# A change to a kernel

A Trainium2 kernel in raw Bass. Each change is traced through the code before it is run; then its result is given, and at the end why.

## The inputs

From the reference program:

~~~python
D_MODEL = 1024
BATCH = 1
SEQ = 512
DEPTH = 2
N_MIXERS = 2
N_A = (DEPTH + 1) // 2
N_B = DEPTH // 2
A_HEADS = 16
A_KV_HEADS = 4
A_GROUP = A_HEADS // A_KV_HEADS
A_HEAD_DIM = 64
A_QKV = A_HEADS * A_HEAD_DIM + 2 * A_KV_HEADS * A_HEAD_DIM
WINDOW = 128
BLK = 128
B_HEADS = 16
Q_LORA = 384
KV_LORA = 256
NOPE_DIM = 64
ROPE_DIM = 32
V_DIM = 64
B_IN = Q_LORA + KV_LORA + ROPE_DIM
ROPE_THETA = 10000.0
D_FF = int(math.ceil(8 * D_MODEL / 3 / 256) * 256)
EPS = 1e-6
NEG = -1e30
kernel_name = "hybrid_swa_sink_alibi_mla_swiglu_encoder"
_drawn_inputs = setup_inputs
def setup_inputs(seed: int = 0) -> dict:
    key = jax.random.key(seed)
    ks = jax.random.split(key, 20)
    def w(k, shape, fan_in):
        return jax.random.normal(k, shape, jnp.float32) * (fan_in ** -0.5)
    def gain(k, shape):
        return 1.0 + 0.02 * jax.random.normal(k, shape, jnp.float32)
    x = jax.random.normal(ks[0], (BATCH, SEQ, D_MODEL), jnp.float32)
    offset = jax.random.randint(ks[1], (BATCH, 1), 0, 1024, dtype=jnp.int32)
    positions = offset + jnp.arange(SEQ, dtype=jnp.int32)[None, :]
    return {
        "x": x,
        "positions": positions,
        "norm_mix": gain(ks[2], (DEPTH, D_MODEL)),
        "norm_ffn": gain(ks[3], (DEPTH, D_MODEL)),
        "a_w_qkv": w(ks[4], (N_A, D_MODEL, A_QKV), D_MODEL),
        "a_sink": 0.5 * jax.random.normal(ks[5], (N_A, A_HEADS), jnp.float32),
        "a_w_o": w(ks[6], (N_A, A_HEADS * A_HEAD_DIM, D_MODEL), A_HEADS * A_HEAD_DIM),
        "b_w_in": w(ks[7], (N_B, D_MODEL, B_IN), D_MODEL),
        "b_g_q": gain(ks[8], (N_B, Q_LORA)),
        "b_g_kv": gain(ks[9], (N_B, KV_LORA)),
        "b_w_uq": w(ks[10], (N_B, Q_LORA, B_HEADS * (NOPE_DIM + ROPE_DIM)), Q_LORA),
        "b_w_ukv": w(ks[11], (N_B, KV_LORA, B_HEADS * (NOPE_DIM + V_DIM)), KV_LORA),
        "b_w_o": w(ks[12], (N_B, B_HEADS * V_DIM, D_MODEL), B_HEADS * V_DIM),
        "ffn_w_gu": w(ks[13], (DEPTH, D_MODEL, 2 * D_FF), D_MODEL),
        "ffn_w_down": w(ks[14], (DEPTH, D_FF, D_MODEL), D_FF),
        "final_norm": gain(ks[15], (D_MODEL,)),
    }
def setup_inputs(seed=0):
    import zlib
    import numpy as np
    out = dict(_drawn_inputs(seed))
    spreads = {}
    factors = {'norm_mix': 5.948,
     'norm_ffn': 2.866,
     'a_sink': 5.193,
     'b_g_q': 8.0,
     'b_g_kv': 8.0,
     'final_norm': 2.86}
    for name, (base, spread) in spreads.items():
        noise = np.random.default_rng([zlib.crc32(name.encode()), seed]).standard_normal(out[name].shape)
        drawn = base * np.exp(spread * noise) if base else spread * noise
        out[name] = __import__('jax').numpy.asarray(drawn.astype(out[name].dtype))
    for name, factor in factors.items():
        out[name] = (out[name] * factor).astype(out[name].dtype)
    return out
~~~

## The kernel

This version passes the check below. Parts that the changes do not touch are left out, as marked.

~~~python
from contextlib import ExitStack
import numpy as np
import concourse.bass as bass
from concourse import mybir
F32 = mybir.dt.float32
F32R = mybir.dt.float32r
I32 = mybir.dt.int32
ALU = mybir.AluOpType
ACT = mybir.ActivationFunctionType
AX_X = mybir.AxisListType.X
P = 128
D = 1024
KD = D // P
T = 512
NT = T // P
HEADS = 16
GROUPS = 4
HG = HEADS // GROUPS
HD = 64
WINDOW = 128
QL, KVL, ROPE, NOPE = 384, 256, 32, 64
# ... lines 22 to 28 left out
SLOT = HALF * P
# ... lines 30 to 38 left out
W_COLS = KD * P
# ... lines 40 to 53 left out
A_SCORE_BANKS = (0, 1, 2, 7)
# ... lines 55 to 78 left out
def two_pi_parts():
    rest, parts = 2.0 * np.pi, []
    for _ in range(4):
        m, e = np.frexp(rest)
        part = float(np.ldexp(np.floor(m * 2048.0), int(e) - 11))
# ... lines 84 to 86 left out
def build(nc, x, positions, norm_mix, norm_ffn, a_w_qkv, a_sink, a_w_o, b_w_in, b_g_q, b_g_kv,
          b_w_uq, b_w_ukv, b_w_o, ffn_w_gu, ffn_w_down, final_norm, out):
    ctx = ExitStack()
    with ctx:
# ... lines 91 to 97 left out
            t, place["at"] = tile_at(name, shape, dtype, place["at"])
            return t
        def region(start, specs):
            tiles, at = [], start
            for name, shape, dtype in specs:
                t, at = tile_at(name, shape, dtype, at)
                tiles.append(t)
            return tiles
        h = tile("h", [P, KD, T])
        x_hi = tile("x_hi", [P, KD, T], F32R)
        x_lo = tile("x_lo", [P, KD, T], F32R)
# ... lines 109 to 112 left out
        scratch = place["at"]
        place["at"] += scratch_size
        w_raw = [tile(f"w_raw{s}", [P, SLOT]) for s in range(2)]
        w_hi = [tile(f"w_hi{s}", [P, SLOT], F32R) for s in range(2)]
        w_lo = [tile(f"w_lo{s}", [P, SLOT], F32R) for s in range(2)]
        ident = tile("ident", [P, P])
        ones = tile("ones", [P, 2])
        rs_t = tile("rs_t", [P, T])
        rs_n = tile("rs_n", [P, 8])
        ms_n = tile("ms_n", [P, 3, 8])
        gains = tile("gains", [P, 4, KD, 1])
        g_q = tile("g_q", [P, QL // P])
        g_kv = tile("g_kv", [P, KVL // P])
        minus_sink = tile("minus_sink", [P, HEADS])
        q_gain = tile("q_gain", [P, HEADS // 2])
        sink_in = tile("sink_in", [P, HEADS])
        stat = tile("stat", [P, 3, 8])
        sums_n = tile("sums_n", [P, 8])
        lat_stat = tile("lat_stat", [P, 4, 8])
        q_scale = tile("q_scale", [P, NT])
        cos_n = tile("cos_n", [P, NT, ROPE])
# ... lines 134 to 139 stand in the diff
            region(scratch, [
                ("q_tmp", [P, 2, T], F32), ("aq_hi", [P, 2, 2, T], F32R), ("aq_lo", [P, 2, 2, T], F32R),
                ("ks_hi", [P, 2, T], F32R), ("ks_lo", [P, 2, T], F32R),
                ("kx_hi", [P, 2, T], F32R), ("kx_lo", [P, 2, T], F32R),
                ("s_a", [P, 2, HG, SA], F32),
                ("apt_hi", [P, 2, 3, T], F32R), ("apt_lo", [P, 2, 3, T], F32R),
                ("av", [P, NT, GROUPS, 2 * HD], F32R), ("oa_tmp", [P, 2 * P], F32), ("oa_sum", [P, 2 * P], F32),
                ("spare_hi", [P, W_COLS], F32R), ("spare_lo", [P, W_COLS], F32R)])
        near = [tile_at(f"near{qb}", [P, 3 * P], F32, scratch + scratch_size + qb * 4 * SLOT + 4 * W_COLS)[0]
                for qb in range(NT)]
        (k_f,) = region(scratch + 36 * 1024, [("k_f", [P, 2, T], F32)])
        q_raw0, q_raw1, q_hi0, q_hi1, q_lo0, q_lo1 = region(scratch + 49184, [
# ... lines 152 to 154 left out
        q01_raw, q01_hi, q01_lo = (q_raw0, q_raw1), (q_hi0, q_hi1), (q_lo0, q_lo1)
        pos_k, pos_q, dist_i = region(ot_start + 16 * 1024, [
            ("pos_k", [P, T], I32), ("pos_q", [P, NT], I32), ("dist_i", [P, NT, 3 * P], I32)])
# ... lines 158 to 167 left out
        bq_hi, bq_lo, bk_hi, bk_lo = region(x_start, [
            ("bq_hi", [P, HG, T], F32R), ("bq_lo", [P, HG, T], F32R),
            ("bk_hi", [P, HG, T], F32R), ("bk_lo", [P, HG, T], F32R)])
        cq_hi, cq_lo, ckv_hi, ckv_lo, q_n, bv, o_tmp, o_sum, s_b, bpt_hi, bpt_lo, rope_a = region(scratch, [
            ("cq_hi", [P, QL // P, T], F32R), ("cq_lo", [P, QL // P, T], F32R),
            ("ckv_hi", [P, KVL // P, T], F32R), ("ckv_lo", [P, KVL // P, T], F32R),
            ("q_n", [P, NT, HG * QK], F32),
            ("bv", [P, NT, HG, 2 * HD], F32R), ("o_tmp", [P, T], F32), ("o_sum", [P, T], F32),
            ("s_b", [P, 2, HG, T], F32),
            ("bpt_hi", [P, 2, NT, T], F32R), ("bpt_lo", [P, 2, NT, T], F32R),
            ("rope_a", [P, T], F32)])
        krope_t = ss1
        rope_b = rs_t
        lat, lat_sq = region(scratch + 54 * 1024, [("lat", [P, NT, B_IN], F32), ("lat_sq", [P, QL], F32)])
        banks = [ctx.enter_context(nc.psum_tensor(f"bank{i}", [P, T], F32)) for i in range(8)]
        lat_banks = [banks[b] for b in (0, 1, 2, 3, 4, 5, 2, 5)]
        first_q_banks = [banks[b] for b in (0, 6, 7, 1)]
        def sem(name):
# ... lines 186 to 191 stand in the diff
        oa_read = sem("oa_read")
        oa_rounded = sem("oa_rounded")
        q01_in = [sem("q0_in"), sem("q1_in")]
        q01_hi_ready = sem("q01_hi_ready")
        q01_ready = sem("q01_ready")
        q01_used = sem("q01_used")
        k_f_ready = sem("k_f_ready")
        k_hi_half = sem("k_hi_half")
        k_lo_half = sem("k_lo_half")
# ... lines 201 to 208 left out
        w_ready = sem("w_ready")
        w_used = sem("w_used")
# ... lines 211 to 220 left out
        pt_done = sem("pt_done")
        pt_hi_ready = sem("pt_hi_ready")
        pt_free = sem("pt_free")
        s_done = sem("s_done")
        o_done = sem("o_done")
        o_hi_ready = sem("o_hi_ready")
        o_free = sem("o_free")
        o_read = sem("o_read")
        o_rounded = sem("o_rounded")
# ... lines 230 to 235 stand in the diff
        ss_ready = sem("ss_ready")
        st_done = sem("st_done")
        ms_ready = sem("ms_ready")
        rms_n = sem("rms_n")
        rs_step = sem("rs_step")
        rs_n_ready = sem("rs_n_ready")
# ... lines 242 to 280 left out
        def f(ap):
            return ap.bitcast(F32)
        third_block = {C_WOA: (spare_hi[:], spare_lo[:]),
                       C_WOB: tuple(t[:].rearrange("p k t -> p (k t)")[:, 0:W_COLS] for t in (cq_hi, cq_lo))}
        def raw_part(s, cols, kv):
            w = w_raw[s][:, 0:cols]
            return w if not kv else w.rearrange("p (b c d) -> p b c d", c=2, d=HD)
        def split_part(w, s, cols, kv):
            w = w[s][:, 0:cols]
            return w if not kv else w.rearrange("p (c b d) -> p b c d", c=2, d=HD)
# ... lines 291 to 296 left out
        K_ORDER = [6, 7, 4, 5, 0, 1, 2, 3]
        LAST = KD - 1
        T_HALVES = (slice(0, T // 2), slice(T // 2, T))
        OUT_HALVES = (slice(0, D // 2), slice(D // 2, D))
        LAST_BANKS, LAST_TURNS = (7, 6), (4, 2)
        late_sums = (banks[0][:, 0:4], banks[1][:, 0:4])
        K_HALVES = ((slice(W_COLS // 2, W_COLS), slice(0, W_COLS // 2)),
# ... lines 304 to 310 stand in the diff
        norms = [
            Norm(0, 0, None, None, (None, None), sums_n[:], O_NORM0),
            Norm(1, 2, proj_free, U_WOA, later, banks[4][:, 0:8], O_NORM1),
            Norm(2, 1, proj_free, U_DOWN0, later, banks[0][:, 0:8], None),
            Norm(3, 3, proj_free, U_WOB, later, banks[4][:, 0:8], O_NORM3),
            Norm(4, None, proj_free, U_DOWN1, later, banks[5][:, 0:8], None)]
        qkv_v = a_w_qkv[0].rearrange("(k p) (j n) -> p k j n", p=P, n=P)
        v_v = a_w_qkv[0].rearrange("(k p) n -> p k n", p=P)
# ... lines 319 to 323 left out
        ukv_v = b_w_ukv[0].rearrange("(k p) (g n) -> p k g n", p=P, n=HG * 2 * HD)
        block = ctx.enter_context(nc.Block())
        @block.sync
        def _(sp):
            def load(c2, s, src, cols):
                if not (isinstance(c2, int) and c2 == 0):
                    wait(sp, w_ready, 2 * c2 + s - 1)
# ... lines 331 to 344 stand in the diff
            with nc.allow_non_contiguous_dma(reason="positions by partition"):
                sp.dma_start(pos_q[:], positions[0].rearrange("(t p) -> p t", p=P)).then_inc(near_in, 16)
            sp.dma_start(sink_in[:], a_sink[0].partition_broadcast(P)).then_inc(near_in, 16)
            for s in range(2):
                load(C_V // 2, s, v_v[:, 4 * s:4 * s + 4, (HEADS + GROUPS) * HD:], GROUPS * HD)
            for i, g in enumerate((norm_mix[1], norm_ffn[0], norm_ffn[1])):
                load_gain(i + 1, g, small_in)
            with nc.allow_non_contiguous_dma(reason="gains by partition"):
                sp.dma_start(g_q[:], b_g_q[0].rearrange("(k p) -> p k", p=P)).then_inc(small_in, 16)
                sp.dma_start(g_kv[:], b_g_kv[0].rearrange("(k p) -> p k", p=P)).then_inc(small_in, 16)
            sp.wait_ge(ks_ready, 2)
            for src, dst in ((ks_hi, kx_hi), (ks_lo, kx_lo)):
                for half in range(2):
                    there, here = slice((1 - half) * HD, (2 - half) * HD), slice(half * HD, (half + 1) * HD)
                    sp.dma_start(f(dst[there, :, :]), f(src[here, :, :])).then_inc(kx_in, 16)
            for g in range(1, GROUPS):
                for s in range(2):
                    load(C_Q // 2 + g - 1, s, qkv_v[:, :, 2 * g + s, :], P)
# ... lines 363 to 377 left out
            sp.wait_ge(w_used, C_WOA + 1)
            with nc.allow_non_contiguous_dma(reason="positions by partition"):
                sp.dma_start(pos_r[:], positions[0].rearrange("(t p) -> p t", p=P)).then_inc(pos_in, 16)
# ... lines 381 to 387 left out
            sp.wait_ge(w_used, C_WOB + 1)
# ... lines 389 to 392 left out
            for t in range(2):
                sp.wait_ge(out_ready[t], 1)
                sp.dma_start(ov[:, t, :], out_n[:, t, :]).then_inc(out_sent, 16)
            for piece, cols in enumerate(OUT_HALVES):
                for t in (2, 3):
                    sp.wait_ge(out_ready[t % 2], 2 + piece)
                    sp.dma_start(ov[:, t, cols], out_n[:, t, cols]).then_inc(out_sent, 16)
            sp.wait_ge(out_sent, 16 * (2 + 4))
        @block.gpsimd
        def _(pool):
            def w_split_hi(c2, s, cols, kv=False):
                wait(pool, w_in[s], 16 * c2 + 16)
                if not (isinstance(c2, int) and c2 == 0):
                    wait(pool, w_used, 2 * c2 + s - 1)
# ... lines 407 to 417 left out
            pool.memset(sums_n[:], 1.0).then_inc(ss_ready, KD)
            pool.memset(ident[:], 0.0).then_inc(pool_consts, 1)
            pool.wait_ge(pool_consts, 1)
            pool.affine_select(out=ident[:], in_=ident[:], compare_op=ALU.not_equal, fill=1.0, base=0,
                               pattern=[[-1, P]], channel_multiplier=1).then_inc(pool_consts, 1)
            for s in range(2):
                pool.wait_ge(w_in[s], 16)
# ... lines 425 to 431 stand in the diff
                k0, nk = A_KB[qb]
                pool.tensor_tensor(dist_i[:, qb, 0:nk * P], pos_k[:, k0 * P:(k0 + nk) * P],
                                   pos_q[:, qb:qb + 1].to_broadcast([P, nk * P]), ALU.subtract).then_inc(near_p, 1)
            for s in range(2):
                w_split_hi(C_V // 2, s, 4 * GROUPS * HD)
# ... lines 437 to 454 left out
            def a_w_lo(c2, s):
                pool.wait_ge(w_hi_ready, 2 * c2 + s + 1)
                pool.wait_ge(w_ready, 2 * c2 + s)
                pool.tensor_tensor(w_lo[s][:, 0:W_COLS], w_raw[s][:, 0:W_COLS], f(w_hi[s][:, 0:W_COLS]), ALU.subtract)                     .then_inc(w_ready, 1)
# ... lines 459 to 467 left out
            def a_o_split(b):
# ... lines 469 to 472 left out
                pool.tensor_tensor(ot_lo_q[:, b // NT, :, b % NT, :], oa_sum_q, f(hi), ALU.subtract).then_inc(o_free, 1)
            def third_hi(c0):
# ... lines 475 to 477 left out
                if c0 == C_WOA:
                    pool.wait_ge(w_used, C_Q + 1)
# ... lines 480 to 542 left out
            def ffn_half(layer, half, n, next_cols):
                c2 = ((C_FFN0, C_FFN1)[layer] + half * C_HALF) // 2
                j0 = (2 * layer + half) * HALF
                def hidden(j, cols, first=False, second=False):
# ... lines 547 to 554 left out
                    pool.tensor_tensor(gate_s[:], gate_s[:], rs_t[:], ALU.mult).then_inc(silu_rs_ready, 1)
# ... lines 556 to 614 left out
            for hd in (2, 3):
                pool.wait_ge(krope_pool, hd - 1)
                pool.tensor_tensor(bk_lo[NOPE:QK, hd, :], krope_t[NOPE:QK, :], f(bk_hi[NOPE:QK, hd, :]),
                                   ALU.subtract).then_inc(krope_pool, 1)
# ... lines 619 to 628 left out
            def o_split(pair):
# ... lines 630 to 632 left out
                pool.tensor_tensor(ot_lo[:, pair, :], o_sum[:], f(ot_hi[:, pair, :]), ALU.subtract).then_inc(o_free, 1)
            def b_w_rest(g, s):
# ... lines 635 to 638 left out
                pool.wait_ge(w_ready, 2 * c2 + s)
                pool.tensor_tensor(split_part(w_lo, s, cols, kv), raw_part(s, cols, kv), f(split_part(w_hi, s, cols, kv)),
                                   ALU.subtract).then_inc(w_ready, 1)
# ... lines 642 to 707 left out
            pool.wait_ge(w_ready, C_WOB + 2)
            pool.tensor_tensor(lo, w_raw[0][:, 0:W_COLS], f(hi), ALU.subtract).then_inc(w_ready, 1)
            wo_phase(norms[3], C_WOB)
            ffn_half(1, 0, None, W_COLS)
            ffn_half(1, 1, norms[4], 0)
        @block.scalar
        def _(act):
            def split_x(n, m, b, src=None):
                src = h[:, m, :] if src is None else src
                wait(act, n.block_sem, n.block_base + m + 1)
                if n.gain is not None:
                    act.activation(x_hi[:, m, :], src, ACT.Copy, scale=gains[:, n.gain, m, :]) \
                        .then_inc(x_hi_ready, 1)
                if n.number or not isinstance(m, int):
                    wait(act, ss_ready, n.base + m - 1)
                act.activation(n.sq[:, b, :], src, ACT.Square).then_inc(sq_ready, 1)
# ... lines 724 to 765 stand in the diff
            act.activation(lat_stat[:, 0, 0:1], ones[:, 0:1], ACT.Exp)
            for m in range(2):
                act.wait_ge(k_f_ready, m + 1)
                act.activation(ks_hi[:, m, :], k_f[:, m, :], ACT.Copy).then_inc(kp_hi_ready, GROUPS)
            def a_q_hi(m):
                act.wait_ge(q_tmp_ready, m + 1)
                if m >= 4:
                    act.wait_ge(s_done, 16 * (m // 2 - 1))
                act.activation(aq_hi[:, m // 2 % 2, m % 2, :], q_tmp[:, m % 2, :], ACT.Copy).then_inc(q_hi_ready, 1)
            def a_v_hi(t):
                if t < NT - 1:
                    act.wait_ge(v_done, t + 1)
                else:
                    act.wait_ge(w_used, C_V + 2)
                bank = banks[6 - t % 2][:, t // 2 * GROUPS * HD:(t // 2 + 1) * GROUPS * HD]
                act.activation(av[:, t, :, 0:HD], bank.rearrange("p (g d) -> p g d", g=GROUPS), ACT.Copy,
                               scale=rs_n[:, 2 * t:2 * t + 1]).then_inc(v_hi_ready, 1)
# ... lines 783 to 790 left out
            def a_pt_hi(b, i):
                unit = a_unit(b, i)
                act.wait_ge(pt_done, unit + 1)
                if i == 0 and b >= 2:
                    act.wait_ge(o_done, b - 1)
                act.activation(apt_hi[:, b % 2, i, :], banks[3 + unit % 2][:], ACT.Copy).then_inc(pt_hi_ready, 1)
            def a_w_hi(c2, s):
                act.wait_ge(w_in[s], 16 * c2 + 16)
                act.wait_ge(w_used, 2 * c2 + s - 1)
                act.wait_ge(w_hi_ready, 2 * c2 + s)
                act.activation(w_hi[s][:, 0:W_COLS], w_raw[s][:, 0:W_COLS], ACT.Copy).then_inc(w_hi_ready, 1)
            def a_o_shift(b):
# ... lines 803 to 806 left out
                act.activation(oa_tmp[HD:P, :], banks[5][0:HD, 2 * P:4 * P], ACT.Copy).then_inc(o_hi_ready, 1)
            oa_sum_q = oa_sum[:].rearrange("p (a q) -> p a q", a=2)
            def a_o_hi(b):
                act.wait_ge(oa_read, b + 1)
                act.activation(ot_hi_q[:, b // NT, :, b % NT, :], oa_sum_q, ACT.Copy).then_inc(oa_rounded, 1)
# ... lines 812 to 882 left out
            def ffn_half(layer, half, n):
                u0 = (U_FFN0, U_FFN1)[layer] + half * C_HALF
                j0 = (2 * layer + half) * HALF
                def hidden(j, gates):
# ... lines 887 to 889 left out
                    act.activation(f_hi[:, j, :], hid[:], ACT.Copy).then_inc(f_hi_ready, 1)
# ... lines 891 to 900 left out
            act.activation(half_sin[:], ang[:], ACT.Sin, scale=0.5).then_inc(tab_a, 1)
            act.activation(sin_n[:, :, 16:32], ang[:], ACT.Sin).then_inc(tab_a, 1)
            ffn_half(0, 1, norms[2])
            def lat_copy(t):
                if t < NT - 1:
                    act.wait_ge(lat_done, t + 1)
                else:
                    act.wait_ge(w_used, C_LAT + 4)
                act.activation(lat[:, t, 0:QL], banks[2 * t][:, 0:QL], ACT.Copy).then_inc(lat_q_ready, 1)
            def lat_square(t):
# ... lines 911 to 913 left out
                act.activation(lat_sq[:], lat[:, t, 0:QL], ACT.Square, scale=QL ** -0.5,
                               accum_out=lat_stat[:, 0, t:t + 1]).then_inc(lsq_ready, 1)
            def b_pt_hi(unit, src, dst, scale):
                wait(act, pt_done, unit + 1)
                act.activation(dst, src, ACT.Copy, scale=scale).then_inc(pt_hi_ready, 1)
# ... lines 919 to 934 left out
            act.activation(lat_stat[:, 1, :], lat_stat[:, 0, :], ACT.Sqrt).then_inc(lrms_ready, 1)
# ... lines 936 to 938 left out
            def b_q_out(g, t):
                if t == 0 and g:
                    act.wait_ge(pt_done, T_B + B_Q[g - 1][3] + 1)
                u = B_PROJ_Q[g][t]
                act.wait_ge(proj_done, u + 1)
                src = banks[6 + u % 2] if g else first_q_banks[t]
                act.activation(q_n[:, t, :], src[:, 0:HG * QK], ACT.Copy,
                               scale=q_scale[:, t:t + 1]).then_inc(q_out_ready, 1)
# ... lines 947 to 952 left out
            def b_q_hi(g, hd):
                u = T_B + B_Q[g][hd]
                act.wait_ge(pt_done, u + 1)
                act.activation(bq_hi[0:QK, hd, :], banks[3 + u % 2][0:QK, :], ACT.Copy).then_inc(pt_hi_ready, 1)
# ... lines 957 to 971 left out
            act.activation(krope_t[NOPE:QK, :], banks[0][0:ROPE, :], ACT.Copy).then_inc(krope_copied, 1)
            b_q_out(0, NT - 1)
            act.wait_ge(krope_copied, 1)
            act.activation(bk_hi[NOPE:QK, 0, :], krope_t[NOPE:QK, :], ACT.Copy).then_inc(krope_hi, 1)
            def krope_copy(hd):
                act.activation(bk_hi[NOPE:QK, hd, :], krope_t[NOPE:QK, :], ACT.Copy).then_inc(krope_hi, 1)
            def expo(hd, qb):
                u = HG * hd + qb
                if hd >= 2 and qb == 0:
                    act.wait_ge(pt_done, T_B + B_T[hd - 2][3] + 1)
# ... lines 982 to 984 left out
            def pt_hi(hd, i):
                u = T_B + B_T[hd][i]
                act.wait_ge(pt_done, u + 1)
                act.activation(bpt_hi[:, hd % 2, i, :], banks[3 + u % 2][:], ACT.Copy).then_inc(pt_hi_ready, 1)
            def o_shift(hd):
# ... lines 990 to 993 left out
                act.activation(o_tmp[here, :], banks[5][there, :], ACT.Copy).then_inc(o_hi_ready, 1)
            def o_hi(pair):
                act.wait_ge(o_read, 2 * pair + 2)
                act.activation(ot_hi[:, pair, :], o_sum[:], ACT.Copy).then_inc(o_rounded, 1)
# ... lines 998 to 1123 left out
            for half in range(2):
                cols = T_HALVES[half]
                act.wait_ge(proj_free, U_DOWN1 + LAST + half + 1)
                act.wait_ge(ss_ready, norms[4].base + LAST - 1)
                act.activation(norms[4].sq[:, 1, cols], h_fin[:, 1, cols], ACT.Square).then_inc(sq_ready, 1)
# ... lines 1129 to 1138 left out
        def _(pe):
            def product(o, lh, ll, rh, rl, start, stop, mark=False):
                first = pe.matmul(o, ll, rh, start=start, stop=False)
                if mark:
                    first.then_inc(w_used, 1)
# ... lines 1144 to 1147 left out
            def project(c2, s, unit, unit_base, src_hi, src_lo, blocks=KD, ready=None):
                pe.wait_ge(w_ready, 2 * c2 + s + 1)
# ... lines 1150 to 1157 left out
                last.then_inc(w_used, 1)
            def wo_part(c0, u0, s, ks, mark=False):
                if ks[0] == 0:
                    pe.wait_ge(w_ready, c0 + s + 1)
                    pe.wait_ge(proj_free, u0 + s - 1)
                if ks[-1] < KD - 1:
                    pe.wait_ge(o_free, O_B + ks[-1] + 1)
                for k in ks:
                    wh, wl = w_block(s, P, k)
                    last = product(banks[6 + s][:], wh, wl, ot_hi[:, k, :], ot_lo[:, k, :], k == 0, k == KD - 1,
                                   mark and k == ks[0])
                if ks[-1] == KD - 1:
                    last.then_inc(w_used, 1)
# ... lines 1171 to 1176 left out
            def spread(n):
                pe.wait_ge(rs_n_ready, n.number + 1)
                if n.o_index:
                    pe.wait_ge(o_free, n.o_index)
                for t in range(NT):
                    last = pe.transpose(banks[5][:, t * P:(t + 1) * P],
# ... lines 1183 to 1244 stand in the diff
                    pe.wait_ge(proj_free, 1)
                if t == 1:
                    pe.wait_ge(o_free, O_NORM0 + 1)
                if t >= 2:
                    pe.wait_ge(v_ready, t - 1)
                cols = GROUPS * HD
                for k in range(KD):
                    if t == 0 and k % 4 == 0:
                        pe.wait_ge(w_ready, C_V + k // 4 + 1)
                    wh, wl = w_block(k // 4, cols, k % 4)
                    at = slice(t * P, (t + 1) * P)
                    last = product(banks[6 - t % 2][:, t // 2 * cols:(t // 2 + 1) * cols], x_hi[:, k, at], x_lo[:, k, at],
# ... lines 1257 to 1259 left out
                else:
                    last.then_inc(w_used, 2)
            def a_scores(b, i):
                g, n = divmod(b, NT)
                k0, nk = a_keys(b)
                if b == 0:
# ... lines 1266 to 1272 stand in the diff
                    pe.wait_ge(q_ready, 2 * g + i + 1)
                for k_low, q_low in ((False, True), (True, False), (False, False)):
                    for odd in range(2):
                        rows = slice(odd * HD, (odd + 1) * HD)
                        q = (aq_lo if q_low else aq_hi)[rows, g % 2, i, n * P:(n + 1) * P]
                        here = odd == g % 2
                        kt = (ks_lo if here else kx_lo) if k_low else (ks_hi if here else kx_hi)
                        ins = pe.matmul(banks[A_SCORE_BANKS[2 * i + odd]][:, 0:nk * P], q,
                                        kt[rows, g // 2, k0 * P:(k0 + nk) * P],
                                        start=q_low, stop=not (k_low or q_low))
                        if not (k_low or q_low):
                            ins.then_inc(s_done, 1)
            def a_turn(b, i):
# ... lines 1286 to 1295 left out
                last.then_inc(pt_done, 1)
# ... lines 1297 to 1310 left out
            def a_q_step(m, k):
                c = C_Q + m - 2
                if k == 0:
                    pe.wait_ge(w_ready, c + 1)
# ... lines 1315 to 1322 left out
                if k == KD - 1:
                    last.then_inc(w_used, 1)
            def a_wo_step(m, k):
                if k == 0:
                    pe.wait_ge(w_ready, C_WOA + m + 1)
                    if m == 0:
                        pe.wait_ge(q_tmp_ready, HEADS // 2)
# ... lines 1330 to 1404 left out
            def wo_phase(c0, u0, o_count, early):
# ... lines 1406 to 1410 left out
                pe.wait_ge(w_ready, c0 + 3)
# ... lines 1412 to 1416 left out
                third(range(early, KD)).then_inc(w_used, 1)
# ... lines 1418 to 1421 left out
            def ffn_half(layer, half, n, fin=None):
# ... lines 1423 to 1425 left out
                if n is not None:
                    def part(c, bank, blocks):
                        if blocks[0] == 0:
                            pe.wait_ge(w_ready, 2 * c2 + c + 1)
                            pe.wait_ge(proj_free, u0 if bank >= 6 else u0 - 1)
                        for k in blocks:
                            pe.wait_ge(x_ready, n.base + k + 1)
# ... lines 1433 to 1438 left out
                    part(0, 0, [KD - 1]).then_inc(w_used, 1)
                    sum_partitions(n)
                    part(1, 1, [KD - 3, KD - 2, KD - 1]).then_inc(w_used, 1)
                    part(2, 6, range(KD // 2))
                    spread(n)
                    part(2, 6, range(KD // 2, KD)).then_inc(w_used, 1)
                    part(3, 7, range(KD)).then_inc(w_used, 1)
# ... lines 1446 to 1455 left out
                def turn(m0, s):
# ... lines 1457 to 1460 left out
                    last.then_inc(pt_done, 1)
# ... lines 1462 to 1474 left out
            def last_pair(c2, down, turn):
# ... lines 1476 to 1486 left out
                def late(half):
# ... lines 1488 to 1494 left out
                    last.then_inc(pt_done, 1)
                    if half == 0:
                        pe.wait_ge(ss_ready, norms[4].base + KD)
# ... lines 1498 to 1632 left out
            def transposes(hd, i, mark=False):
# ... lines 1634 to 1642 left out
                last.then_inc(pt_done, 1)
            def values(hd, i, mark=False):
# ... lines 1645 to 1654 left out
                if mark:
                    first.then_inc(w_used, 1)
# ... lines 1657 to 1819 left out
        def _(dve):
            def w_split_lo(c2, s, cols, kv=False):
                wait(dve, w_hi_ready, 2 * c2 + s + 1)
                dve.tensor_tensor(split_part(w_lo, s, cols, kv), raw_part(s, cols, kv), f(split_part(w_hi, s, cols, kv)),
                                  ALU.subtract) \
                    .then_inc(w_ready, 1)
            def w_half_lo(c2, s, cols, part, kv=False):
                if part == 0:
                    wait(dve, w_hi_ready, 2 * c2 + s + 1)
                    at = slice(0, cols // 2)
                else:
                    at = slice(cols // 2, cols)
# ... lines 1832 to 1836 left out
                ins = dve.tensor_tensor(lo, raw, f(hi), ALU.subtract)
                if part:
                    ins.then_inc(w_ready, 1)
            def split_x_lo(n, m):
                wait(dve, x_hi_ready, n.base + m + 1)
                dve.scalar_tensor_tensor(x_lo[:, m, :], h[:, m, :], gains[:, n.gain, m, :], f(x_hi[:, m, :]),
                                         ALU.mult, ALU.subtract).then_inc(x_ready, 1)
            steps = [0]
            def rs_stepped(ins):
                steps[0] += 1
                ins.then_inc(rs_step, 1)
                dve.wait_ge(rs_step, steps[0])
            def mean_square(n):
                if n.number:
                    dve.wait_ge(st_done, n.number)
                else:
                    dve.wait_ge(x_sq_ready, NT)
                dve.tensor_scalar(ms_n[:, 0, :], n.sums, 1.0 / D, EPS, ALU.mult, ALU.add).then_inc(ms_ready, 1)
            def invert_n(n):
                if n.number:
                    mean_square(n)
# ... lines 1858 to 1863 left out
            def take_rs_t(n):
                dve.wait_ge(rs_spread, {0: 1, 1: 2, 3: 3}[n.number])
                dve.tensor_copy(rs_t[:], banks[5][:]).then_inc(o_free, 1)
                dve.wait_ge(o_free, n.o_index + 1)
            dve.memset(ones[:], 1.0).then_inc(vec_consts, 1)
# ... lines 1869 to 1911 stand in the diff
                dve.wait_ge(near_p, qb + 1)
                view = near[qb][:, 0:nk * P]
                dve.tensor_copy(view, dist_i[:, qb, 0:nk * P]).then_inc(near_v, 1)
                dve.wait_ge(near_v, 2 * qb + 1)
                dve.scalar_tensor_tensor(view, view, -1.0, view, ALU.mult, ALU.min).then_inc(near_v, 1)
            near_distance(0)
            for m in range(2):
                dve.wait_ge(k_f_ready, m + 1)
                dve.wait_ge(kp_hi_ready, GROUPS * (m + 1))
                dve.tensor_tensor(ks_lo[:, m, :], k_f[:, m, :], f(ks_hi[:, m, :]), ALU.subtract).then_inc(ks_ready, 1)
# ... lines 1922 to 1924 left out
            for s in range(2):
                w_split_lo(C_V // 2, s, 4 * GROUPS * HD)
            def a_q_out(m):
                if m < 2:
                    dve.wait_ge(q01_used, m + 1)
                else:
                    dve.wait_ge(w_used, C_Q + m - 1)
# ... lines 1932 to 1959 left out
            def a_pt_lo(b, i):
                unit = a_unit(b, i)
                dve.wait_ge(pt_hi_ready, unit - T_A + 1)
                dve.tensor_tensor(apt_lo[:, b % 2, i, :], banks[3 + unit % 2][:], f(apt_hi[:, b % 2, i, :]),
                                  ALU.subtract).then_inc(pt_free, 1)
# ... lines 1965 to 1971 left out
            def a_o_lo(b):
                dve.wait_ge(oa_rounded, b + 1)
                dve.tensor_tensor(ot_lo_q[:, b // NT, :, b % NT, :], oa_sum_q, f(ot_hi_q[:, b // NT, :, b % NT, :]),
                                  ALU.subtract).then_inc(o_free, 1)
# ... lines 1976 to 1993 left out
            dve.tensor_tensor(spare_lo[:], w_raw[0][:, 0:W_COLS], f(spare_hi[:]), ALU.subtract).then_inc(w_ready, 1)
# ... lines 1995 to 2053 left out
            dve.wait_ge(w_ready, C_WOA + 2)
# ... lines 2055 to 2060 left out
            dve.tensor_tensor(lo, w_raw[0][:, 0:W_COLS], f(hi), ALU.subtract).then_inc(w_ready, 1)
# ... lines 2062 to 2067 left out
            def add_to_h(c, bank_s, m, used, dst=None):
                wait(dve, w_used, used)
# ... lines 2070 to 2085 left out
            def ffn_half(layer, half, n, next_cols, mid=None):
                c2 = ((C_FFN0, C_FFN1)[layer] + half * C_HALF) // 2
                j0 = (2 * layer + half) * HALF
                def hidden(j, cols, first=False, second=False):
# ... lines 2090 to 2095 left out
                    def gate(j, bank):
                        wait(dve, w_used, 2 * c2 + 2 * j + 1)
                        if not (isinstance(j, int) and j0 + j == 0):
                            wait(dve, silu_ready, j0 + j)
                        dve.tensor_tensor(gate_t[:], banks[bank][:], rs_t[:], ALU.mult).then_inc(proj_free, 1)
# ... lines 2101 to 2107 left out
                    wait(dve, w_used, 2 * c2 + 2 * j + 2)
# ... lines 2109 to 2113 left out
                    dve.tensor_tensor(f_lo[:, j, :], hid[:], f(f_hi[:, j, :]), ALU.subtract).then_inc(f_ready, 1)
# ... lines 2115 to 2121 left out
                def turned(m, s):
                    wait(dve, pt_done, T_FIN + m + 1)
# ... lines 2124 to 2127 left out
                def pair(i, cols):
                    for s in range(2):
                        m = 2 * i + s
                        if final and not (isinstance(i, int) and i == 0):
                            wait(dve, pt_done, T_FIN + m - 1)
# ... lines 2133 to 2304 left out
            def b_k_lo(g, i):
                bank = banks[6 + B_PROJ_K[g][i] % 2]
                for b in range(2):
                    dve.wait_ge(kp_hi_ready, 2 * GROUPS + 4 * g + 2 * i + b + 1)
                    ins = dve.tensor_tensor(bk_lo[0:NOPE, 2 * i + b, :], bank[b * HD:(b + 1) * HD, :],
# ... lines 2310 to 2528 left out
~~~

## The check

Each version is built for the chip and then run in the instruction-level simulator with its race detector on. The run must end, and the outputs must be finite and agree with the reference within bounds. A version can fail by a data race, a semaphore race, a deadlock, NaN or inf, wrong values, a read of memory that it has not written, or a refusal by the build. The simulator fills memory that was never written with NaN and refuses most reads of bytes that still belong to an earlier tile.

## Change 1, to the kernel above

~~~diff
--- before.py
+++ after.py
@@ -134,6 +134,7 @@
         sin_n = tile("sin_n", [P, NT, ROPE])
         x_start = ot_start - 2 * 4 * KD * T
         (x_n,) = region(ot_start, [("x_n", [P, NT, D], F32)])
+        (gain_rows,) = region(scratch, [("gain_rows", [KD, P], F32)])
         (x_sq,) = region(scratch + 4 * 1024, [("x_sq", [P, NT, D], F32)])
         (q_tmp, aq_hi, aq_lo, ks_hi, ks_lo, kx_hi, kx_lo, s_a, apt_hi, apt_lo, av, oa_tmp, oa_sum,
          spare_hi, spare_lo) = \
@@ -186,6 +187,8 @@
             return ctx.enter_context(nc.semaphore(name))
         x_in = [sem(f"x_in{i}") for i in range(NT)]
         gain_in = sem("gain_in")
+        gain_turned = sem("gain_turned")
+        gain_ready = sem("gain_ready")
         small_in = sem("small_in")
         pos_in = sem("pos_in")
         near_in = sem("near_in")
@@ -230,6 +233,8 @@
         x_sq_ready = sem("x_sq_ready")
         h_act = sem("h_act")
         h_dve = sem("h_dve")
+        half_hi = sem("half_hi")
+        half_lo = sem("half_lo")
         x_hi_ready = sem("x_hi_ready")
         x_ready = sem("x_ready")
         sq_ready = sem("sq_ready")
@@ -304,7 +309,14 @@
                     (slice(0, W_COLS // 2), slice(W_COLS // 2, W_COLS)))
         K_ROUNDS = ((slice(W_COLS // 2, W_COLS * 3 // 4), slice(W_COLS * 3 // 4, W_COLS), slice(0, W_COLS // 2)),
                     K_HALVES[1])
-        X_ORDER = [2, 0, 1, 3, 4, 5, 6, 7]
+        X_BANKS = ((0, 1, 2, 3), (4, 5, 2, 3))
+        K_BANKS = ((6, 7), (0, 1))
+        def x_part(half, pos):
+            k = K_ORDER[pos]
+            return k, banks[X_BANKS[half][pos // 2]][:, k % 2 * (T // 2):(k % 2 + 1) * (T // 2)]
+        def x_pair(half, j):
+            k = K_ORDER[2 * j]
+            return slice(k, k + 2), banks[X_BANKS[half][j]][:].rearrange("p (c n) -> p c n", c=2)
         later = (sq1, ss1)
         U_DOWN0 = U_FFN0 + C_HALF + 2 * HALF
         U_DOWN1 = U_FFN1 + C_HALF + 2 * HALF
@@ -331,14 +343,13 @@
                 dst = w_raw[s][:, 0:src.shape[1] * cols].rearrange("p (k n) -> p k n", n=cols)
                 sp.dma_start(dst, src).then_inc(w_in[s], 16)
             xv = x[0].rearrange("(t p) d -> p t d", p=P)
-            for t in range(NT):
-                sp.dma_start(x_n[:, t, :], xv[:, t, :]).then_inc(x_in[t], 16)
+            for half in range(2):
+                for t in (2 * half, 2 * half + 1):
+                    sp.dma_start(x_n[:, t, :], xv[:, t, :]).then_inc(x_in[t], 16)
+                load(0, half, v_v[:, 4 - 4 * half:8 - 4 * half, HEADS * HD:(HEADS + GROUPS) * HD], GROUPS * HD)
             def load_gain(i, g, landed):
                 with nc.allow_non_contiguous_dma(reason="gains by partition"):
                     sp.dma_start(gains[:, i, :, 0], g.rearrange("(k p) -> p k", p=P)).then_inc(landed, 16)
-            load_gain(0, norm_mix[0], gain_in)
-            for s in range(2):
-                load(0, s, v_v[:, 4 - 4 * s:8 - 4 * s, HEADS * HD:(HEADS + GROUPS) * HD], GROUPS * HD)
             for i in range(2):
                 sp.dma_start(q01_raw[i][:].rearrange("p (k n) -> p k n", n=P), qkv_v[:, :, i, :]).then_inc(q01_in[i], 16)
             sp.dma_start(pos_k[:], positions[0].partition_broadcast(P)).then_inc(near_in, 16)
@@ -425,7 +436,15 @@
                 for half in K_ROUNDS[s]:
                     pool.tensor_scalar(w_hi[s][:, half], w_raw[s][:, half], 1.0, 1.0, ALU.mult, ALU.mult) \
                         .then_inc(k_hi_half, 1)
+                for part in range(2):
+                    pool.wait_ge(k_hi_half, 2 + 2 * s + part)
+                    half = K_HALVES[s][part]
+                    pool.tensor_tensor(w_lo[s][:, half], w_raw[s][:, half], f(w_hi[s][:, half]), ALU.subtract) \
+                        .then_inc(w_ready if part else k_lo_half, 1)
             pool.nop().then_inc(w_hi_ready, 2)
+            for i in range(2):
+                pool.wait_ge(q01_in[i], 16)
+                pool.tensor_scalar(q01_hi[i][:], q01_raw[i][:], 1.0, 1.0, ALU.mult, ALU.mult).then_inc(q01_hi_ready, 1)
             pool.wait_ge(near_in, 3 * 16)
             pool.wait_ge(rs_n_ready, 1)
             for qb in range(NT):
@@ -724,42 +743,39 @@
             def rms(n):
                 act.wait_ge(ms_ready, n.number + 1)
                 act.activation(ms_n[:, 1, :], ms_n[:, 0, :], ACT.Sqrt).then_inc(rms_n, 1)
+            act.dma_start(gain_rows[:], norm_mix[0].rearrange("(k p) -> k p", p=P)).then_inc(gain_in, 16)
             act.wait_ge(ss_ready, KD)
             def x_square(t):
                 act.wait_ge(x_in[t], 16)
                 act.activation(x_sq[:, t, :], x_n[:, t, :], ACT.Square, accum_out=sums_n[:, 2 * t:2 * t + 1]) \
                     .then_inc(x_sq_ready, 1)
-            def x_high(pos):
-                k = K_ORDER[pos]
-                if pos < 2:
-                    act.wait_ge(h_dve, pos + 1)
-                    src = h[:, k, :]
-                else:
-                    act.wait_ge(pt_done, pos + 1)
-                    src = banks[k][:]
-                act.activation(x_hi[:, k, :], src, ACT.Copy, scale=gains[:, 0, k, :]).then_inc(x_hi_ready, 1)
-            def take_h(m):
-                act.wait_ge(x_ready, X_ORDER.index(K_ORDER.index(m)) + 1)
-                act.activation(h[:, m, :], banks[m][:], ACT.Copy).then_inc(h_act, 1)
-            def q01_high(i):
-                act.wait_ge(q01_in[i], 16)
-                act.activation(q01_hi[i][:], q01_raw[i][:], ACT.Copy).then_inc(q01_hi_ready, 1)
+            def x_high(half, pos):
+                act.wait_ge(pt_done, 4 * half + pos // 2 + 1)
+                k, src = x_part(half, pos)
+                act.activation(x_hi[:, k, T_HALVES[half]], src, ACT.Copy, scale=gains[:, 0, k, :]).then_inc(half_hi, 1)
+            def take_h(half, j):
+                act.wait_ge(half_lo, 8 * half + 2 * j + 2)
+                ks, src = x_pair(half, j)
+                act.activation(h[:, ks, T_HALVES[half]], src, ACT.Copy).then_inc(h_act, 1)
+            act.activation(lat_stat[:, 0, 1:2], sums_n[:, 1:2], ACT.Square)
             x_square(0)
+            act.wait_ge(gain_ready, 1)
+            for pos in range(KD):
+                x_high(0, pos)
             x_square(1)
+            x_high(1, 0)
+            x_high(1, 1)
+            take_h(0, 2)
+            take_h(0, 3)
+            for pos in range(2, KD):
+                x_high(1, pos)
+            act.nop().then_inc(x_hi_ready, KD)
+            take_h(1, 1)
             x_square(2)
-            act.wait_ge(gain_in, 16)
-            for pos in X_ORDER:
-                x_high(pos)
+            take_h(1, 2)
+            take_h(1, 3)
             x_square(3)
-            q01_high(0)
-            take_h(5)
-            take_h(4)
-            take_h(3)
-            q01_high(1)
             rms(norms[0])
-            take_h(0)
-            take_h(1)
-            take_h(2)
             act.wait_ge(x_sq_ready, NT)
             act.nop().then_inc(sq_ready, KD)
             act.wait_ge(vec_consts, 1)
@@ -1183,62 +1199,103 @@
                                         rs_n[:, 2 * t:2 * t + 1].to_broadcast([P, P]), ident[:])
                 last.then_inc(rs_spread, 1)
             pe.wait_ge(pool_consts, 2)
-            def k_pair(pos, w_low, x_low):
+            def x_turn(t, j):
+                for k in K_ORDER[2 * j:2 * j + 2]:
+                    at = k % 2 * (T // 2) + t % 2 * P
+                    last = pe.transpose(banks[X_BANKS[t // 2][j]][:, at:at + P], x_n[:, t, k * P:(k + 1) * P], ident[:])
+                if t % 2:
+                    last.then_inc(pt_done, 1)
+            def k_high(half, pos):
+                pe.wait_ge(half_hi, 8 * half + pos + 1)
+                pe.wait_ge(k_hi_half, (1, 2, 3, 3, 4, 4, 5, 5)[pos])
+                for s in range(2):
+                    if half == 1 and pos == 0:
+                        pe.wait_ge(h_dve, s + 1)
+                    k_step(half, pos, s, w_hi, x_hi, pos == 0, False)
+            def k_x_low(half, pos):
+                pe.wait_ge(half_lo, 8 * half + pos + 1)
+                for s in range(2):
+                    k_step(half, pos, s, w_hi, x_lo, False, False)
+            def k_w_low(half, pos):
+                if pos % 4 < 2:
+                    pe.wait_ge(k_lo_half, pos // 4 + 1)
+                else:
+                    pe.wait_ge(w_ready, pos // 4 + 1)
+                for s in range(2):
+                    last = k_step(half, pos, s, w_lo, x_hi, False, pos == KD - 1)
+                    if half == 1 and pos == KD - 1:
+                        last.then_inc(w_used, 1)
+            def k_step(half, pos, s, w, xs, start, stop):
                 k = K_ORDER[pos]
-                if w_low:
-                    if pos < KD // 2:
-                        pe.wait_ge(*((k_lo_half, 1) if pos < 2 else (w_ready, 1)))
-                    else:
-                        pe.wait_ge(*((k_lo_half, 2) if pos < 6 else (w_ready, 2)))
-                elif x_low:
-                    pe.wait_ge(x_ready, X_ORDER.index(pos) + 1)
-                else:
-                    pe.wait_ge(x_hi_ready, X_ORDER.index(pos) + 1)
-                    pe.wait_ge(k_hi_half, (1, 2, 3, 3, 4, 4, 5, 5)[pos])
-                w = (w_lo if w_low else w_hi)[pos // 4]
-                x = (x_lo if x_low else x_hi)[:, k, :]
-                for s in range(2):
-                    if pos == 0 and not (w_low or x_low):
-                        pe.wait_ge(h_dve, s + 1)
-                    at = k % 4 * GROUPS * HD + s * P
-                    last = pe.matmul(banks[6 + s][:], w[:, at:at + P], x, start=pos == 0 and not (w_low or x_low),
-                                     stop=pos == KD - 1 and w_low)
-                    if pos == KD - 1 and w_low:
-                        last.then_inc(w_used, 1)
-            for t in range(NT):
-                pe.wait_ge(x_in[t], 16)
-                for m in K_ORDER:
-                    last = pe.transpose(banks[m][:, t * P:(t + 1) * P], x_n[:, t, m * P:(m + 1) * P], ident[:])
-                    if t == NT - 1:
-                        last.then_inc(pt_done, 1)
-            pe.wait_ge(h_dve, 1)
-            for i in range(6):
+                at = k % 4 * GROUPS * HD + s * P
+                return pe.matmul(banks[K_BANKS[half][s]][:, 0:T // 2], w[pos // 4][:, at:at + P], xs[:, k, T_HALVES[half]],
+                                 start=start, stop=stop)
+            for i in range(8):
                 pe.matmul(banks[6][:, 0:P], ident[:], ident[:], start=True, stop=True)
-            k_pair(0, False, False)
-            k_pair(1, False, False)
-            k_pair(0, False, True)
-            k_pair(2, False, False)
-            k_pair(1, False, True)
-            k_pair(3, False, False)
-            k_pair(2, False, True)
-            k_pair(3, False, True)
-            for pos in range(KD // 2):
-                k_pair(pos, True, False)
-            for pos in range(KD // 2, KD):
-                k_pair(pos, False, False)
-                k_pair(pos, False, True)
-            for pos in range(KD // 2, KD):
-                k_pair(pos, True, False)
+            pe.wait_ge(x_in[0], 16)
+            for j in range(4):
+                x_turn(0, j)
+            pe.wait_ge(gain_in, 16)
+            pe.transpose(banks[5][:, 0:KD], gain_rows[:], ident[0:KD, 0:KD]).then_inc(gain_turned, 1)
+            pe.wait_ge(x_in[1], 16)
+            for j in range(4):
+                x_turn(1, j)
+            for pos in range(4):
+                k_high(0, pos)
+            k_x_low(0, 0)
+            k_x_low(0, 1)
+            pe.wait_ge(x_in[2], 16)
+            x_turn(2, 0)
+            pe.wait_ge(gain_ready, 1)
+            x_turn(2, 1)
+            k_w_low(0, 0)
+            k_w_low(0, 1)
+            pe.wait_ge(x_in[3], 16)
+            x_turn(3, 0)
+            x_turn(3, 1)
+            k_x_low(0, 2)
+            k_x_low(0, 3)
+            k_w_low(0, 2)
+            k_w_low(0, 3)
+            k_high(1, 0)
+            k_high(1, 1)
+            k_high(0, 4)
+            k_high(0, 5)
+            k_x_low(0, 4)
+            k_x_low(0, 5)
             pe.wait_ge(h_act, 1)
-            spread(norms[0])
+            x_turn(2, 2)
+            x_turn(3, 2)
+            k_high(0, 6)
+            k_high(0, 7)
+            pe.wait_ge(h_act, 2)
+            x_turn(2, 3)
+            x_turn(3, 3)
+            k_x_low(0, 6)
+            k_x_low(0, 7)
+            for pos in range(4, KD):
+                k_w_low(0, pos)
+            k_x_low(1, 0)
+            k_x_low(1, 1)
+            k_w_low(1, 0)
+            k_w_low(1, 1)
+            for pos in range(2, KD, 2):
+                k_high(1, pos)
+                k_high(1, pos + 1)
+                k_x_low(1, pos)
+                k_x_low(1, pos + 1)
+                k_w_low(1, pos)
+                k_w_low(1, pos + 1)
             pe.wait_ge(vec_consts, 1)
-            pe.wait_ge(h_act, 3)
             for i in range(2):
                 pe.wait_ge(q01_ready, i + 1)
+                pe.wait_ge(*((h_act, 5), (h_dve, 3))[i])
                 for k in range(KD):
                     at = slice(k * P, (k + 1) * P)
                     last = product(banks[3 + i][:], q01_hi[i][:, at], q01_lo[i][:, at], x_hi[:, k, :], x_lo[:, k, :],
                                    k == 0, k == KD - 1)
+                    if i == 0 and k == 3:
+                        spread(norms[0])
                 last.then_inc(q01_used, 1)
             def a_v(t):
                 if t == 0:
@@ -1266,7 +1323,7 @@
                     pe.wait_ge(ks_ready, 2)
                     pe.wait_ge(kx_in, 4 * 16)
                     pe.wait_ge(proj_free, 2)
-                    pe.wait_ge(h_act, KD - 2)
+                    pe.wait_ge(h_act, 5)
                 else:
                     pe.wait_ge(a_read, 4 * (b - 1) + 2 * i + 2)
                 if n == 0:
@@ -1869,43 +1926,45 @@
             for i in range(HEADS):
                 dve.memset(q_gain[i % 2 * HD:(i % 2 + 1) * HD, i // 2:i // 2 + 1], HD ** -0.5 / SLOPES[i]) \
                     .then_inc(q_gain_ready, 1)
-            def x_low(pos):
-                m = K_ORDER[pos]
-                dve.wait_ge(x_hi_ready, X_ORDER.index(pos) + 1)
-                if pos < 2:
-                    dve.wait_ge(h_dve, pos + 1)
-                src = h[:, m, :] if pos < 2 else banks[m][:]
-                dve.scalar_tensor_tensor(x_lo[:, m, :], src, gains[:, 0, m, :], f(x_hi[:, m, :]),
-                                         ALU.mult, ALU.subtract).then_inc(x_ready, 1)
-            def k_low(s, part):
-                dve.wait_ge(k_hi_half, 2 + 2 * s + part)
-                half = K_HALVES[s][part]
-                dve.tensor_tensor(w_lo[s][:, half], w_raw[s][:, half], f(w_hi[s][:, half]), ALU.subtract) \
-                    .then_inc(w_ready if part else k_lo_half, 1)
+            def x_low(half, pos):
+                dve.wait_ge(half_hi, 8 * half + pos + 1)
+                k, src = x_part(half, pos)
+                dve.scalar_tensor_tensor(x_lo[:, k, T_HALVES[half]], src, gains[:, 0, k, :], f(x_hi[:, k, T_HALVES[half]]),
+                                         ALU.mult, ALU.subtract).then_inc(half_lo, 1)
+            def take_h(half, j):
+                ks, src = x_pair(half, j)
+                dve.tensor_copy(h[:, ks, T_HALVES[half]], src).then_inc(h_dve, 1)
             def q01_low(i):
                 dve.wait_ge(q01_hi_ready, i + 1)
                 dve.tensor_tensor(q01_lo[i][:], q01_raw[i][:], f(q01_hi[i][:]), ALU.subtract).then_inc(q01_ready, 1)
-            for pos in range(2):
-                dve.wait_ge(pt_done, pos + 1)
-                dve.tensor_copy(h[:, K_ORDER[pos], :], banks[K_ORDER[pos]][:]).then_inc(h_dve, 1)
-            dve.wait_ge(gain_in, 16)
-            for pos in X_ORDER[:4]:
-                x_low(pos)
-            k_low(0, 0)
-            k_low(0, 1)
-            for pos in X_ORDER[4:]:
-                x_low(pos)
-            mean_square(norms[0])
-            k_low(1, 0)
-            k_low(1, 1)
+            dve.wait_ge(gain_turned, 1)
+            dve.tensor_copy(gains[:, 0, :, 0], banks[5][:, 0:KD]).then_inc(gain_ready, 1)
+            dve.wait_ge(gain_ready, 1)
+            x_low(0, 0)
+            x_low(0, 1)
+            take_h(0, 0)
+            x_low(0, 2)
+            x_low(0, 3)
+            take_h(0, 1)
+            for pos in range(4, KD):
+                x_low(0, pos)
+            x_low(1, 0)
+            x_low(1, 1)
+            take_h(1, 0)
+            for pos in range(2, KD):
+                x_low(1, pos)
+            dve.nop().then_inc(x_ready, KD)
             dve.nop().then_inc(pt_free, KD)
             q01_low(0)
+            q01_low(1)
+            mean_square(norms[0])
             invert_n(norms[0])
-            q01_low(1)
             take_rs_t(norms[0])
             for m in range(2):
                 dve.wait_ge(w_used, m + 1)
-                dve.tensor_tensor(k_f[:, m, :], banks[6 + m][:], rs_t[:], ALU.mult).then_inc(k_f_ready, 1)
+                for half, cols in enumerate(T_HALVES):
+                    ins = dve.tensor_tensor(k_f[:, m, cols], banks[K_BANKS[half][m]][:, 0:T // 2], rs_t[:, cols], ALU.mult)
+                ins.then_inc(k_f_ready, 1)
             dve.nop().then_inc(proj_free, 2)
             def near_distance(qb):
                 nk = A_KB[qb][1]
~~~

### Trace

1. The hunks in order.
- New region `gain_rows` [8, 128] at `scratch`.
- New semaphores `gain_turned`, `gain_ready`, `half_hi`, `half_lo`.
- `X_ORDER` gives way to `X_BANKS`, `K_BANKS`, `x_part`, `x_pair`.
- Sync: x loads interleave with the key weights; `load_gain(0, ...)` leaves.
- GpSimd takes over the `w_lo` subtractions (`k_hi_half`, `k_lo_half`, `w_ready`) and the `q01_hi` copies.
- ScalarE: DMA of `gain_rows`; `x_high` and `take_h` per half; a dummy Square.
- TensorE: transposes per half into banks 0 to 5, keys into banks 6, 7 and 0, 1; `spread` moves into the q01 loop.
- `a_scores` waits for `h_act` 5.
- VectorE: copies gains out of bank 5; `x_low` and `take_h` per half; `k_f` in two halves.

2. Gain path. `act.dma_start(gain_rows[:], ...)` raises `gain_in` to 16; TensorE waits, transposes [8,128] into `banks[5][:, 0:KD]`, fp32, increments `gain_turned`. VectorE waits, copies to `gains[:, 0, :, 0]`, increments `gain_ready`, and both ScalarE and VectorE wait for it. Element [p, k] is `norm_mix[0][128k+p]`, the old layout. `gain_rows` fills bytes 0 to 511 of `scratch`, below `x_sq` at 4096, shared with `q_tmp`, whose writes follow `q01_used`, later on TensorE than that transpose. `pe.wait_ge(gain_ready, 1)` stands before `x_turn(2, 1)`, the next write of bank 5.

3. `pt_done`. `x_turn` increments for odd t: (1,0..3) give 1 to 4, then (3,0), (3,1), (3,2), (3,3) give 5 to 8. `x_high(half, pos)` waits for `4*half + pos//2 + 1`: (0,0) 1, (0,7) 4, (1,0) 5, (1,7) 8. The total is 8, as before, matching `pt_free` by KD. Columns: k=6, t=1 lands at 128; k=7, t=0 at 256; `x_part` reads k%2*256 onward, 256 wide. Layouts agree.

4. Can ScalarE and VectorE use one bank together? `x_part(0, 0)` gives k=6, `banks[0][:, 0:256]`; `x_part(0, 1)` gives k=7, `banks[0][:, 256:512]`. Both span all 128 partitions.
- ScalarE: `x_high(0,0)` waits `pt_done` 1, reads bank 0, raises `half_hi` to 1. `x_high(0,1)` waits `pt_done` 1 again, already met, and reads bank 0. It has no wait on `half_lo`.
- VectorE: `x_low(0,0)` waits `half_hi` 1 and reads `banks[0][:, 0:256]`.
So VectorE's read is released by the completion of `x_high(0,0)`, the moment `x_high(0,1)` is next on ScalarE, in the same bank. Neither waits for the other. The Trainium skill, "PSUM — Partial Sum Buffer", states that two different engines on one bank and quadrant collide, read against read included, at disjoint columns too.
The removed code gave each k a whole bank (`banks[k][:]`), and for pos 0 and 1 both engines read `h`. There `x_low(pos)` followed `x_high(pos)` and ScalarE's `take_h` waited on `x_ready`, so each bank had one reader at a time. The pairing of two k in one bank is new. The pattern recurs in bank 1 (`x_low(0,2)` against `x_high(0,3)`), banks 2, 3, then 4, 5, 2, 3. This pair stays open.

5. The `take_h` reads. VectorE's `take_h(0,0)` follows `x_low(0,1)`, which waited `half_hi` 2, so ScalarE is finished with bank 0. ScalarE's `take_h(0,2)` waits `half_lo` 6, `(0,3)` 8, `(1,1)` 12, `(1,2)` 14, `(1,3)` 16: each covers both `x_low` of its bank. Coverage of `h`: VectorE (0,0), (0,1), (1,0); ScalarE the other five; all eight pairs, `h_act` ends at 5, `h_dve` at 3.

6. Bank reuse by TensorE. `k_high(1,0)` waits `h_dve` 1 before bank 0 and 2 before bank 1. `h_act` 1 and 2 guard `x_turn(2,2)` in bank 2 and `x_turn(2,3)` in bank 3. The q01 loop waits `h_act` 5 for bank 3 and `h_dve` 3 for bank 4; the last `k_x_low(1,7)` waited `half_lo` 16. `spread` writes bank 5 after `h_act` 5, which includes `take_h(1,1)`. The warm-up matmuls in bank 6 precede `k_high(0,0)` with `start=True`. In this phase each of banks 6, 7, 0, 1 holds one key group, started at pos 0, and no transpose enters banks 0 or 1 after `k_high(1,0)`.

7. Deadlock? `k_high(1,0)` needs `half_hi` 9: `x_high(1,0)` needs `pt_done` 5, issued earlier on TensorE. `h_act` 1 needs `half_lo` 6, which needs `half_hi` 6 and `pt_done` 3. `k_high(1,2)` needs `half_hi` 11, `pt_done` 6. `spread` needs `rs_n_ready` 1: `mean_square` needs `x_sq_ready` 4, after `take_h(1,3)` and `half_lo` 16, all upstream. VectorE's `q01_low(1)` precedes `mean_square` and needs only GpSimd's copies, which stand before `pool.wait_ge(rs_n_ready, 1)`. No cycle in the printed lines.

8. GpSimd counts. s=0 raises `k_hi_half` to 3; part 0 waits 2 and reads the upper half, written by rounds 1 and 2; part 1 waits 3. s=1 raises it to 5; waits 4 and 5. `k_w_low`: pos 0, 1 wait `k_lo_half` 1; pos 2, 3 `w_ready` 1; pos 4, 5 `k_lo_half` 2; pos 6, 7 `w_ready` 2. For k=6, `at` is 512, the upper half; for k=0, slot 1, the lower half. All operands are in SBUF. The Sync loads precede the q01 loads and, at c2 = 0, wait for nothing.

9. The `nop` signals. `act.nop().then_inc(x_hi_ready, KD)` and `dve.nop().then_inc(x_ready, KD)` replace increments on engine instructions. The same PSUM page warns that a nop's increment is no completion signal. TensorE's readers of `x_hi` and `x_lo` in this phase use `half_hi` and `half_lo` counts, up to 16, instead. Later waits use `n.base + m + 1`, meant to exceed 8; the `Norm` lines are left out.

10. Dummy Square. It reads `sums_n[:, 1:2]` after `ss_ready` KD, which the memset raises, and writes `lat_stat[:, 0, 1:2]`. `x_square` accumulates into even columns only, so the bytes differ. `lat_square` rewrites that column much later on the same engine.

11. `k_f`. For m, the wait `w_used` m+1 rides on the last matmul into bank m; the TensorE page states that matmuls complete in program order, so banks 6 and 7 are finished too. Only the second half's instruction increments `k_f_ready`; both go through VectorE's in-order queue to disjoint columns. ScalarE's read of the first half depends on that order, a lesser risk, and later than step 4.

12. Weighing. Counts, layouts and TensorE's bank reuse close. The open fault is step 4: `x_low(0,0)` on VectorE and `x_high(0,1)` on ScalarE read bank 0 with no semaphore between them, on every schedule, in the first microseconds. Whether the detector flags two readers at disjoint columns is the remaining doubt. The forecast is a PSUM bank conflict, reported as a data race.

Verdict before the run: it fails with a data race (chance of passing: 30 in 100).

### Result

The version failed with a data race.

~~~text
PsumBankConflict: PSUM bank conflict (core 0): DVE READ(bank0) and the earlier Activation READ(bank0) both use PSUM bank 0, partitions 0-31, and nothing orders them: the earlier instruction is Activation instruction #5 and engine DVE is only synchronized with Activation instructions through #4.
Prior Instruction I-1652 : ACT Activation wait:S[pt_done]>=1 out=[dt.float32r@x_hi_50_set+3584:[[4096, 128], [1, 256]]] in=[dt.float32@bank0_set+256:[[512, 128], [1, 256]], 0, dt.float32@gains_65_set+7:[[32, 128], [1, 1]], 0] func=ActivationFunctionType.Copy  update:S[half_hi]++1
Current Instruction I-7621 : DVE TensorScalarPtr wait:S[half_hi]>=1 out=[dt.float32r@x_lo_51_set+3072:[[4096, 128], [1, 256]]] in=[dt.float32@bank0_set:[[512, 128], [1, 256]], dt.float32@gains_65_set+6:[[32, 128], [1, 1]], dt.float32@x_hi_50_set+3072:[[4096, 128], [1, 256]]] op0=AluOpType.mult reverse0=False op1=AluOpType.subtract reverse1=False apply_transpose=False is_tensor_scalar_addr=False is_scalar_tensor_tensor=True is_tensor_tensor_scan=False negate_second_output=False  update:S[half_lo]++1
~~~

## Trying a fix

Step 4 found it. Instruction I-1652 is `x_high(0, 1)`, I-7621 is `x_low(0, 0)`; `half_hi` 1 covers Activation #4 only, and #5 still reads bank 0. The repair makes `x_low` wait for both `x_high` counts of its bank, which also mends banks 1 to 5.

~~~diff
--- before.py
+++ after.py
@@ -1928,5 +1928,5 @@
                     .then_inc(q_gain_ready, 1)
             def x_low(half, pos):
-                dve.wait_ge(half_hi, 8 * half + pos + 1)
+                dve.wait_ge(half_hi, 8 * half + pos // 2 * 2 + 2)
                 k, src = x_part(half, pos)
                 dve.scalar_tensor_tensor(x_lo[:, k, T_HALVES[half]], src, gains[:, 0, k, :], f(x_hi[:, k, T_HALVES[half]]),
~~~

The waits become 2, 2, 4, 4 up to 16, 16, so ScalarE has left a bank before VectorE enters it; ScalarE returns only in `take_h`, behind `half_lo`. No deadlock follows: the second `x_high` of a pair needs the same `pt_done` count as the first. Increments and totals are unchanged. What could still fail is a second fault that the bank conflict hid, likely around the left-out readers of `h` or the moved `spread`. Chance of passing: 83 in 100.

The patched version passed the check.

The run confirms that the longer wait clears the data race with no deadlock and no second fault, on the simulator and not on a chip. The patch cures the fault and gives up only the overlap of the two engines inside one bank. One forecast claim is false: "ScalarE returns only in `take_h`". `x_high(1, 4)` to `x_high(1, 7)` read banks 2 and 3 again, behind `pt_done` 7 and 8, which follow `h_act` 1 and 2.

## Why change 1 failed

The rule comes from the Trainium skill, "PSUM — Partial Sum Buffer": two different engines may not use one bank and quadrant at once, reads against reads and disjoint columns included. In the old kernel a wait on one `x_hi_ready` count was enough: from pos 2 on each k had its own bank. By that page overlapping reads would harm a chip too: status 1004, and mostly wrong data for colliding readers.

The trace in hindsight. Step 4 decided it and holds: it named the pair that the check reported. The result settles the doubt of step 12, since the detector flags two readers at disjoint columns. Step 7 rested in part on left-out lines for `rs_n_ready`, and step 9 on left-out values for `n.base`. The patched version keeps the `nop` signals of step 9 and the single `k_f_ready` increment of step 11, and the check accepts both.

To carry over. When two of TensorE, ScalarE and VectorE use one PSUM bank in the same 32-partition quadrant, check that every access of one is ordered before or after every access of the other, reads and disjoint columns included. A wait that counts only the access to the same columns leaves that engine's later accesses to that bank unordered.
